# A change to a kernel

A Trainium2 kernel in raw Bass. Each change is traced through the code before it is run; then its result is given, and at the end why.

## The inputs

From the reference program:

~~~python
D_MODEL = 2048
BATCH = 1
SEQ = 256
DEPTH = 1
DEC_BATCH = 8
DEC_SEQ = 8
PAST_LEN = 1024
PAGE_SIZE = 128
HEAD_DIM = 64
A_HEADS = 16
A_PATTERNS = ((128, 1), (512, 4), (2048, 16))
A_WIN = max(w for w, _ in A_PATTERNS)
B_HEADS = 16
B_KV_HEADS = 2
B_GROUP = B_HEADS // B_KV_HEADS
B_WIN = 128
A_WIDTH = A_HEADS * HEAD_DIM
B_WIDTH = B_HEADS * HEAD_DIM
B_KV_WIDTH = B_KV_HEADS * HEAD_DIM
MIX_WIDTH = A_WIDTH + B_WIDTH
IN_WIDTH = 3 * A_WIDTH + B_WIDTH + 2 * B_KV_WIDTH
ATTN_SCALE = HEAD_DIM ** -0.5
N_BUCKETS = 32
MAX_EXACT = N_BUCKETS // 2
MAX_DISTANCE = A_WIN
MEM_LEN = 256
MEM_HEADS = 4
MEM_HEAD_DIM = 128
MEM_WIDTH = MEM_HEADS * MEM_HEAD_DIM
PEER_HEADS = 8
PEER_NKEYS = 128
PEER_EXPERTS = PEER_NKEYS * PEER_NKEYS
PEER_DKEY = 256
PEER_TOPK = 16
TOKEN_BLOCK = 128
BLK = 128
EPS = 1e-6
kernel_name = "hybrid_dilated_swa_peer_decoder_step"
~~~

The reference program's inputs, by name, type and shape:

~~~text
x_prompt: float32 [1, 256, 2048]
x_sample: float32 [8, 8, 2048]
cache_a_k: float32 [1, 8, 1024, 16, 64]
cache_a_v: float32 [1, 8, 1024, 16, 64]
cache_b_k: float32 [1, 8, 128, 2, 64]
cache_b_v: float32 [1, 8, 128, 2, 64]
cache_mem_k: float32 [1, 8, 256, 4, 128]
cache_mem_v: float32 [1, 8, 256, 4, 128]
mem_prompt: float32 [1, 256, 2048]
ln_mix: float32 [1, 2048]
w_in: float32 [1, 2048, 4352]
ln_a_out: float32 [1, 1024]
ln_b_out: float32 [1, 1024]
w_out: float32 [1, 2048, 2048]
b_sinks: float32 [1, 16]
rel_bias: float32 [32, 32]
ln_cross: float32 [1, 2048]
ln_mem: float32 [1, 2048]
w_cq: float32 [1, 2048, 512]
w_ckv: float32 [1, 2048, 1024]
w_co: float32 [1, 512, 2048]
ln_ffn: float32 [1, 2048]
w_pq: float32 [1, 2048, 2048]
sub_keys_1: float32 [1, 128, 128]
sub_keys_2: float32 [1, 128, 128]
expert_u: float32 [1, 16384, 2048]
expert_v: float32 [1, 16384, 2048]
ln_final: float32 [2048]
~~~

## The kernel

This version passes the check below. Parts that the changes do not touch are left out, as marked.

~~~python
import math
from contextlib import ExitStack
import numpy as np
import concourse.bass as bass
from concourse import mybir
F32 = mybir.dt.float32
U32 = mybir.dt.uint32
ALU = mybir.AluOpType
ACT = mybir.ActivationFunctionType
AX_X = mybir.AxisListType.X
P = 128
D = 2048
KT = D // P
NP_TOK, NS_TOK = 256, 64
NT = NP_TOK + NS_TOK
REQ, QPR = 8, 8
HEADS, DH = 16, 64
SCALE = DH ** -0.5
PAST = 1024
MEM, MEM_HEADS, MEM_DH = 256, 4, 128
MEM_SCALE = MEM_DH ** -0.5
EPS = 1e-6
NEG = -1e30
T_QA, T_KA, T_QB, T_KB, T_VA, T_VB, T_IN = 0, 8, 16, 24, 25, 33, 34
VW = 9 * P
USED = 768
FIRST = 256
NEWK = NS_TOK
SW = NEWK + USED
WIN = 15 * QPR
C_MEM, C_IN, C_OUT, C_CQ, C_CO, C_PQ, C_END = 0, 8, 42, 58, 62, 66, 82
WR_N = 4
PH, PK, NKEY = 8, 16, 128
SLOTS = PH * PK
W_IN, W_OUT, W_CQ, W_CO, W_PQ, W_END = 8, 42, 58, 62, 78, 94
RING = 4
def build(nc, d):
    with ExitStack() as ctx:
        def sem(name):
            return ctx.enter_context(nc.semaphore(name))
        def region(name, words):
            return ctx.enter_context(nc.sbuf_tensor(name, [P, words], F32))
        CST = region("CST", 776)
        XT = region("XT", KT * NT)
        WR = region("WR", WR_N * D)
        HT = region("HT", KT * NT)
        QK = region("QK", T_IN * NT)
        VO = region("VO", 3 * VW + KT * NT)
        KV = region("KV", 8 * SW + 6 * 1024)
        VB = region("VB", REQ * P)
        cst_at = [0]
        def const(n):
            cst_at[0] += n
            return CST[:, cst_at[0] - n:cst_at[0]]
        ident, ones = const(P), const(P)
        gains = const(5 * KT)
        G_MIX, G_MEM, G_CROSS, G_FFN, G_AB = (gains[:, i * KT:(i + 1) * KT] for i in range(5))
        sink_prompt, sink_sample = const(HEADS), const(1)
        iota16 = const(PK)
        pair_sel = const(64)
        sub_keys = const(2 * NKEY)
        n_host_const = cst_at[0]
        eps = const(1)
        stat = const(80)
# ... lines 65 to 67 left out
        VT = VO[:, 0:3 * VW].rearrange("p (t w) -> p t w", t=3)
        OT = VO[:, 3 * VW:3 * VW + KT * NT]
# ... lines 70 to 80 left out
        VTF = QK[:, T_VA * NT:T_IN * NT]
# ... lines 82 to 107 left out
        qp = QK[:, 0:KT * 384].rearrange("p (f t) -> p f t", f=KT)
# ... lines 109 to 117 left out
        exp_f = tk[:, 1536:1792]
        eidx_f = tk[:, 1792:1920]
        gexp = [g.rearrange("p (h k) -> p h k", h=PH) for g in (tk[:, 1920:2048], VB[:, 768:896], VB[:, 896:1024])]
        eidx = tk[:, 2048:2432].bitcast(U32).rearrange("p (t s) -> p t s", t=3)
        gate = VB[:, 0:384].rearrange("p (t s) -> p t s", t=3)
        dots = VB[:, 384:768].rearrange("p (t s) -> p t s", t=3)
        pair_gate, pair_idx = tk[:, 2432:2496], tk[:, 2496:2560].bitcast(U32)
        h_tok = [VO[:, t * D:(t + 1) * D] for t in range(3)]
        g_row = VO[:, 3 * D:4 * D]
        u_ring = [KV[:, r * D:(r + 1) * D] for r in range(RING)]
        v_ring = [WR[:, r * D:(r + 1) * D] for r in range(RING)]
        diag = [HT[:, r * P:(r + 1) * P] for r in range(RING)]
        bank = [ctx.enter_context(nc.psum_tensor(f"bank{i}", [P, 512], F32))[:, :] for i in range(4)]
        big = ctx.enter_context(nc.psum_tensor("big", [P, 2048], F32))[:, :]
        bank += [big[:, i * 512:(i + 1) * 512] for i in range(4)]
        s_const, s_memx, s_x, s_tab = sem("consts_in"), sem("mem_in"), sem("x_in"), sem("tables_in")
        s_mask, s_kb, s_vb = sem("mask_in"), sem("kb_in"), sem("vb_in")
        s_w = [sem(f"chunk_in{i}") for i in range(WR_N)]
        s_used = sem("chunk_used")
        s_eps = sem("eps_set")
        s_sq, s_sqadd, s_ss = sem("squares"), sem("squares_added"), sem("square_sums")
        s_rms, s_rs, s_h = sem("rms"), sem("inv_rms"), sem("normed")
        s_ev = sem("evacuated")
        s_memout, s_memev = sem("mem_out"), sem("mem_kept")
        s_bias, s_biasev = sem("bias_ready"), sem("bias_kept")
        s_vt, s_vtev = sem("values_turned"), sem("values_kept")
        s_qz, s_qapart, s_padz = sem("q_zero"), sem("q_apart"), sem("rows_zero")
# ... lines 145 to 153 left out
        s_sP, s_sPev = sem("s_pair_turned"), sem("s_kept")
        s_km = [sem("mem_cache_in0"), sem("mem_cache_in1")]
        s_cS, s_cmax, s_cexp, s_cnrm = sem("c_scores"), sem("c_max"), sem("c_exp"), sem("c_normed")
        s_cT, s_cTev, s_cO, s_cOev = sem("c_turned"), sem("c_turned_kept"), sem("c_out"), sem("c_kept")
        s_cpad = sem("c_pads")
        s_xt, s_xsq, s_xrms, s_ht = sem("x_turned"), sem("x_sq"), sem("x_rms"), sem("h_tok")
        s_grow, s_dup = sem("gain_row_in"), sem("h_dup")
        s_sc, s_scev = sem("k_scores"), sem("k_scores_kept")
        s_dv, s_gx, s_gxe, s_idx = sem("dve_chain"), sem("gate_diff"), sem("gate_exp"), sem("experts_chosen")
        s_ug = [sem(f"u_in{r}") for r in range(RING)]
        s_vg = [sem(f"v_in{r}") for r in range(RING)]
        s_udot, s_gelu, s_coef, s_dg, s_vmm = sem("u_dots"), sem("gelu"), sem("coefs"), sem("diags"), sem("v_added")
        s_res = sem("residual_in_acc")
        s_fsq, s_frms, s_y = sem("y_sq"), sem("y_rms"), sem("y_ready")
        s_ac = sem("act_chain")
        s_attout = sem("attention_outputs")
        s_copy, s_out = sem("cache_copied"), sem("outputs")
        def chunk_wait(eng, c):
            eng.wait_ge(s_w[c % WR_N], 16 * (c // WR_N + 1))
        block = ctx.enter_context(nc.Block())
        N_NORM = {"mem": 0, "mix": 1, "group": 2, "cross": 3, "ffn": 4}
        N_SUM = {"mem": 0, "mix": 1, "group": 2, "cross": 4, "ffn": 5}
        @block.sync
        def _(sp):
            sp.dma_start(mem_x, d["memT"]).then_inc(s_memx, 16)
            sp.dma_start(CST[:, 0:n_host_const], d["consts"]).then_inc(s_const, 16)
            for c in range(WR_N):
                sp.dma_start(WR[:, c * D:(c + 1) * D], d["wall"][c]).then_inc(s_w[c], 16)
            sp.dma_start(XT[:, :], d["xT"]).then_inc(s_x, 16)
            sp.dma_start(tab[:, 0:n_tab], d["tables"]).then_inc(s_tab, 16)
            for c in range(WR_N, C_IN):
                sp.wait_ge(s_used, c - WR_N + 1)
                sp.dma_start(WR[:, (c % WR_N) * D:(c % WR_N + 1) * D], d["wall"][c]).then_inc(s_w[c % WR_N], 16)
            with sp.Fori(0, 8) as i:
                for r in range(WR_N):
                    sp.wait_ge(s_used, i * WR_N + (C_IN + r - WR_N + 1))
                    sp.dma_start(WR[:, r * D:(r + 1) * D], d["wall"][bass.ds(i * WR_N + (C_IN + r), 1)].rearrange("o p w -> (o p) w")).then_inc(s_w[r], 16)
                    for name in ("ka", "va"):
                        src = d[name + "_flat"][bass.ds(i * WR_N + r, 1)].rearrange("o p w -> (o p) w")
                        dst = d[name + "_out"][bass.ds(i * WR_N + r, 1)].rearrange("o p w -> (o p) w")
                        sp.dma_start(dst, src).then_inc(s_copy, 16)
            for c in (C_OUT - 2, C_OUT - 1):
                sp.wait_ge(s_used, c - WR_N + 1)
                sp.dma_start(WR[:, (c % WR_N) * D:(c % WR_N + 1) * D], d["wall"][c]).then_inc(s_w[c % WR_N], 16)
            sp.wait_ge(s_ev, T_IN)
            sp.dma_start(d["kaT_new"], QK[:, T_KA * NT:T_QB * NT]).then_inc(s_attout, 16)
            sp.dma_start(d["kbT_new"], QK[:, T_KB * NT:T_VA * NT]).then_inc(s_attout, 16)
            sp.wait_ge(s_vtev, 9)
            sp.dma_start(d["v_new"], VO[:, 0:2 * VW]).then_inc(s_attout, 16)
            sp.dma_start(d["v_new_s"], VO[0:NS_TOK, 2 * VW:3 * VW]).then_inc(s_attout, 16)
            sp.wait_ge(s_kb, 16)
            sp.dma_start(d["kb_out"], HT[:, 4080:5104]).then_inc(s_attout, 16)
            sp.wait_ge(s_vb, 16)
            sp.dma_start(d["vb_out"], VB[:, :]).then_inc(s_attout, 16)
            sp.wait_ge(s_max, HEADS)
            with sp.Fori(0, (C_PQ - C_OUT) // WR_N) as i:
                for r in range(WR_N):
                    slot = (C_OUT + r) % WR_N
                    sp.wait_ge(s_used, i * WR_N + (C_OUT + r - WR_N + 1))
                    sp.dma_start(WR[:, slot * D:(slot + 1) * D], d["wall"][bass.ds(i * WR_N + (C_OUT + r), 1)].rearrange("o p w -> (o p) w")).then_inc(s_w[slot], 16)
            for c in range(C_PQ, C_PQ + WR_N):
                sp.wait_ge(s_used, W_CO + 4 * (c - C_PQ + 1))
                sp.dma_start(WR[:, (c % WR_N) * D:(c % WR_N + 1) * D], d["wall"][c]).then_inc(s_w[c % WR_N], 16)
            with sp.Fori(0, (C_END - C_PQ) // WR_N - 1) as i:
                for r in range(WR_N):
                    slot = (C_PQ + r) % WR_N
                    sp.wait_ge(s_used, i * WR_N + (W_PQ + r + 1))
                    sp.dma_start(WR[:, slot * D:(slot + 1) * D], d["wall"][bass.ds(i * WR_N + (C_PQ + WR_N + r), 1)].rearrange("o p w -> (o p) w")).then_inc(s_w[slot], 16)
            sp.wait_ge(s_cOev, 10)
            sp.wait_ge(s_h, 16 * 5)
            sp.dma_start(g_row, d["ffn_row"].partition_broadcast(P)).then_inc(s_grow, 16)
            sp.wait_ge(s_ht, 3)
            sp.dma_start(h_tok[2][64:128, :], h_tok[2][0:64, :]).then_inc(s_dup, 16)
            sp.dma_start(g_row, d["fin_row"].partition_broadcast(P)).then_inc(s_grow, 16)
            for t in range(3):
                sp.wait_ge(s_y, t + 1)
                n = P if t < 2 else NS_TOK
                sp.dma_start(d["y"][t * P:t * P + n, :], h_tok[t][0:n, :]).then_inc(s_out, 16)
            sp.wait_ge(s_copy, 2 * 32 * 16)
            sp.wait_ge(s_attout, 6 * 16)
            sp.wait_ge(s_memout, 2 * 16)
            sp.wait_ge(s_out, 3 * 16)
        @block.gpsimd
        def _(pool):
            nc.gpsimd.memset(eps, EPS).then_inc(s_eps, 1)
            pool.dma_start(VB[:, :], d["vb"]).then_inc(s_vb, 16)
            pool.wait_ge(s_memout, 32)
            for k in range(6):
                pool.dma_start(vr[k], d["va"][0, FIRST + k * P:FIRST + (k + 1) * P, :]).then_inc(s_vr[k], 16)
            for j in range(8):
                pool.dma_start(kr[j][:, NEWK:SW], d["kaT"][0, j, :, FIRST:PAST]).then_inc(s_kr[j], 16)
            pool.wait_ge(s_used, W_OUT)
            pool.dma_start(kbT, d["kbT"].rearrange("p (n u) -> p n u", n=REQ)).then_inc(s_kb, 16)
            pool.dma_start(head_mask, d["head_mask"]).then_inc(s_mask, 16)
            for b in (qpad_a[0], qpad_a[1], qpad_b[0], qpad_b[1]):
                nc.gpsimd.memset(b, 0.0).then_inc(s_zero, 1)
            for n in range(1, REQ):
                for j in range(8):
                    pool.wait_ge(s_krused, 8 * (n - 1) + j + 1)
                    pool.dma_start(kr[j][:, NEWK:SW], d["kaT"][n, j, :, FIRST:PAST]).then_inc(s_kr[j], 16)
                for k in range(6):
                    pool.wait_ge(s_vrused, 6 * (n - 1) + k + 1)
                    pool.dma_start(vr[k], d["va"][n, FIRST + k * P:FIRST + (k + 1) * P, :]).then_inc(s_vr[k], 16)
            pool.wait_ge(s_vrused, 6 * REQ)
            for g in range(2):
                if g == 1:
                    pool.wait_ge(s_sPev, 4 * REQ)
                    pool.wait_ge(s_attout, 6 * 16)
                pool.dma_start(km[g].rearrange("p (n w) -> p n w", n=4), d["kmT"][4 * g:4 * g + 4].rearrange("n p w -> p n w")).then_inc(s_km[g], 16)
                pool.dma_start(vm[g].rearrange("p (n w) -> p n w", n=4), d["vm"][4 * g:4 * g + 4].rearrange("n p w -> p n w")).then_inc(s_km[g], 16)
                if g == 0:
                    pool.dma_start(km_p, d["mk_out"]).then_inc(s_km[g], 16)
                    pool.dma_start(vm_p, d["mv_out"]).then_inc(s_km[g], 16)
            def rows(ring, sems, table, idx, n):
                nc.gpsimd.indirect_dma_start(ring[n % RING], None, table, bass.IndirectOffsetOnAxis(idx, 0)).then_inc(sems[n % RING], 16)
            def column(n):
                return eidx[:, n // SLOTS, n % SLOTS:n % SLOTS + 1] if n < 2 * SLOTS else pair_idx[:, n - 2 * SLOTS:n - 2 * SLOTS + 1]
            def u_rows(n):
                pool.wait_ge(s_idx, min(n // SLOTS, 2) + 1)
                if n >= RING:
                    pool.wait_ge(s_udot, n - RING + 1)
                rows(u_ring, s_ug, d["expert_u"], column(n), n)
            def v_rows(n):
                if n >= RING:
                    pool.wait_ge(s_vmm, n + 1)
                rows(v_ring, s_vg, d["expert_v"], column(n), n)
            pool.wait_ge(s_cOev, 10)
            for n in range(SLOTS):
                u_rows(n)
            pool.wait_ge(s_used, W_END)
            nu, nv, n_all = SLOTS, 0, 2 * SLOTS + SLOTS // 2
            lead = 28
            while nv < n_all:
                v_rows(nv)
                nv += 1
                if nv > lead and nu < n_all:
                    u_rows(nu)
                    nu += 1
                if nv == SLOTS:
                    while nu < 2 * SLOTS:
                        u_rows(nu)
                        nu += 1
        @block.scalar
        def _(act):
            nac = [0]
            def link(ins):
                nac[0] += 1
                ins.then_inc(s_ac, 1)
                act.wait_ge(s_ac, nac[0])
            def squares(which, x, width):
                u = N_NORM[which]
                for k in range(KT):
                    if u or k >= 4:
                        act.wait_ge(s_sqadd, 16 * u + k - 3)
                    nc.scalar.activation(sq[:, (k % 4) * NT:(k % 4) * NT + width], x[:, k * width:(k + 1) * width], ACT.Square).then_inc(s_sq, 1)
            def squares_of_stream(which, at):
                u = N_NORM[which]
                for k in range(4):
                    act.wait_ge(s_ev, at + k + 1)
                    act.wait_ge(s_sqadd, 16 * u + k - 3)
                    nc.scalar.activation(sq[:, k * NT:(k + 1) * NT], XT[:, k * NT:(k + 1) * NT], ACT.Square).then_inc(s_sq, 1)
                with act.Fori(1, 4) as i:
                    for r in range(4):
                        act.wait_ge(s_ev, i * 4 + (at + r + 1))
                        act.wait_ge(s_sqadd, i * 4 + (16 * u + r - 3))
                        nc.scalar.activation(sq[:, r * NT:(r + 1) * NT], XT[:, bass.ds(i * (4 * NT) + r * NT, NT)], ACT.Square).then_inc(s_sq, 1)
            def roots(which, width, groups=1):
                before = N_SUM[which]
                for g in range(groups):
                    act.wait_ge(s_ss, before + g + 1)
                    if before + g > 0:
                        act.wait_ge(s_rs, before + g)
                    nc.scalar.activation(rms[:, 0:width], bank[2 + g][:, 0:width], ACT.Sqrt, bias=eps, scale=float(groups) / D).then_inc(s_rms, 1)
            act.wait_ge(s_eps, 1)
            act.wait_ge(s_memx, 16)
# ... lines 329 to 349 left out
            def split_q(p):
                if p == 0:
                    act.wait_ge(s_qz, 1)
                else:
                    act.wait_ge(s_S, p)
                for s in range(2):
                    rows = slice(64 * s, 64 * s + 64)
                    q = QK[rows, ((T_QB if p >= 8 else T_QA) + p % 8) * NT:][:, 0:NP_TOK]
                    ins = nc.scalar.activation(q_apart[rows, s, :], q, ACT.Copy)
                ins.then_inc(s_qapart, 1)
# ... lines 360 to 371 left out
            def turned_p(p):
                for s in range(2):
                    act.wait_ge(s_T, 2 * p + s + 1)
                    if p:
                        act.wait_ge(s_O, 2 * p + s - 1)
                    nc.scalar.activation(probsT_p[:, s, :], bank[s][:, 0:384], ACT.Copy).then_inc(s_Tev, 1)
            split_q(0)
            for it in range(HEADS + 1):
# ... lines 380 to 385 left out
            for n in range(REQ):
                b = 16 + 8 * (n % 2)
                act.wait_ge(s_smax, 2 * n + 1)
                nc.scalar.activation(s_a, s_a, ACT.Exp, bias=stat[:, b:b + 1], scale=1.0, accum_out=stat[:, b + 2:b + 3]).then_inc(s_sexp, 1)
                act.wait_ge(s_smax, 2 * n + 2)
                nc.scalar.activation(s_b, s_b, ACT.Exp, bias=stat[:, b + 1:b + 2], scale=1.0, accum_out=stat[:, b + 3:b + 4])
                nc.scalar.activation(stat[:, b + 4:b + 5], stat[:, b + 1:b + 2], ACT.Exp, bias=sink_sample, scale=1.0).then_inc(s_sexp, 1)
                act.wait_ge(s_sT, 3 * n + 1)
                nc.scalar.activation(pT_a[0:NEWK, 0:P], bank[2][0:NEWK, 0:P], ACT.Copy)
                nc.scalar.activation(pT_a[:, P:384], bank[2][:, P:384], ACT.Copy).then_inc(s_sTev, 1)
                act.wait_ge(s_sT, 3 * n + 2)
                nc.scalar.activation(pT_a[:, 384:896], bank[3][:, 0:512], ACT.Copy).then_inc(s_sTev, 1)
                act.wait_ge(s_sT, 3 * n + 3)
                nc.scalar.activation(pT_b[:, 0:P], bank[7][:, 256:384], ACT.Copy)
                nc.scalar.activation(pT_b[0:NEWK, P:2 * P], bank[7][0:NEWK, 384:512], ACT.Copy).then_inc(s_sTev, 1)
            act.wait_ge(s_attout, 6 * 16)
            act.wait_ge(s_sPev, 4 * REQ)
# ... lines 403 to 406 left out
            def exp_c(u):
                act.wait_ge(s_cmax, u + 1)
                if u >= 2:
                    act.wait_ge(s_cT, u - 1)
                nb = u % 2
                nc.scalar.activation(probs_c[:, nb, :], bank[3 + nb][:, 0:256], ACT.Exp, bias=stat[:, 64 + nb:65 + nb], scale=MEM_SCALE, accum_out=stat[:, 66 + nb:67 + nb]).then_inc(s_cexp, 1)
            def turned_c(u):
                act.wait_ge(s_cT, u + 1)
                if u >= 2:
                    act.wait_ge(s_cO, u - 1)
                nc.scalar.activation(probsT_c[:, u % 2, :], bank[5][:, 0:256], ACT.Copy).then_inc(s_cTev, 1)
            for it in range(11):
                if it < 10:
                    exp_c(it)
                if it >= 1:
                    turned_c(it - 1)
            squares_of_stream("ffn", T_IN + KT + 4)
            roots("ffn", NT)
            for t in range(3):
                m = P if t < 2 else NS_TOK
                act.wait_ge(s_xt, t + 1)
                if t == 0:
                    act.wait_ge(s_h, 80)
                link(nc.scalar.activation(h_tok[t][0:m, :], big[0:m, :], ACT.Square, accum_out=stat[0:m, 30 + t:31 + t]))
                nc.scalar.activation(stat[0:m, 33 + t:34 + t], stat[0:m, 30 + t:31 + t], ACT.Sqrt, bias=eps[0:m, :], scale=1.0 / D).then_inc(s_xrms, 1)
            def gate_exp(t):
                act.wait_ge(s_gx, t + 1)
                nc.scalar.activation(gexp[t], gexp[t], ACT.Exp).then_inc(s_gxe, 1)
            def gelu(t):
                n = SLOTS if t < 2 else SLOTS // 2
                act.wait_ge(s_udot, min((t + 1) * SLOTS, 2 * SLOTS + SLOTS // 2))
                nc.scalar.activation(dots[:, t, 0:n], dots[:, t, 0:n], ACT.Gelu).then_inc(s_gelu, 1)
            def diagonals(t):
                n = SLOTS if t < 2 else SLOTS // 2
                src, w = (ident, P) if t < 2 else (pair_sel, 64)
                act.wait_ge(s_coef, t + 1)
                with act.Fori(0, n // RING) as i:
                    for r in range(RING):
                        act.wait_ge(s_vmm, i * RING + (t * SLOTS + r + 1))
                        nc.scalar.activation(diag[r][:, 0:w], src, ACT.Copy, scale=dots[:, t, bass.ds(i * RING + r, 1)]).then_inc(s_dg, 1)
            def finish(t):
                m = P if t < 2 else NS_TOK
                act.wait_ge(s_vmm, min((t + 1) * SLOTS, 2 * SLOTS + SLOTS // 2) + RING)
                link(nc.scalar.activation(h_tok[t][0:m, :], big[0:m, :], ACT.Square, accum_out=stat[0:m, 40 + t:41 + t]))
                nc.scalar.activation(stat[0:m, 43 + t:44 + t], stat[0:m, 40 + t:41 + t], ACT.Sqrt, bias=eps[0:m, :], scale=1.0 / D).then_inc(s_frms, 1)
            for t in range(3):
                gate_exp(t)
                if t:
                    finish(t - 1)
                gelu(t)
                diagonals(t)
            finish(2)
        @block.vector
        def _(dve):
            ndv = [0]
            def link(ins):
                ndv[0] += 1
                ins.then_inc(s_dv, 1)
                dve.wait_ge(s_dv, ndv[0])
            def add_square(u, k, width, per=KT):
                a, q = acc[k // per], sq[:, (k % 4) * NT:(k % 4) * NT + width]
                dve.wait_ge(s_sq, 16 * u + k + 1)
                if k % per == 0:
                    nc.vector.tensor_copy(a[:, 0:width], q).then_inc(s_sqadd, 1)
                else:
                    dve.wait_ge(s_sqadd, 16 * u + k)
                    nc.vector.tensor_tensor(a[:, 0:width], a[:, 0:width], q, ALU.add).then_inc(s_sqadd, 1)
            def norm(which, x, gain, out, width, groups=1, added=False):
                base = N_SUM[which]
                u = N_NORM[which]
                if not added:
                    for k in range(KT):
                        add_square(u, k, width, KT // groups)
                per = KT // groups
                for g in range(groups):
                    dve.wait_ge(s_rms, base + g + 1)
                    nc.vector.reciprocal(rs[:, 0:width], rms[:, 0:width]).then_inc(s_rs, 1)
                    dve.wait_ge(s_rs, base + g + 1)
                    for k in range(g * per, (g + 1) * per):
                        nc.vector.scalar_tensor_tensor(out=out[:, k * width:(k + 1) * width], in0=x[:, k * width:(k + 1) * width],
                                                       scalar=gain[:, k:k + 1], in1=rs[:, 0:width], op0=ALU.mult, op1=ALU.mult).then_inc(s_h, 1)
                    dve.wait_ge(s_h, 16 * u + (g + 1) * per)
            dve.wait_ge(s_const, 16)
            norm("mem", mem_x, G_MEM, mem_x, MEM)
            norm("mix", XT, G_MIX, HT, NT)
            dve.wait_ge(s_used, W_IN)
            with dve.Fori(0, 8) as i:
                for r in range(4):
                    dve.wait_ge(s_used, i * 4 + (W_IN + r + 1))
                    nc.vector.tensor_scalar(QK[:, bass.ds(i * (4 * NT) + r * NT, NT)], bank[r % 2][:, 0:NT], 1.0, None, ALU.mult).then_inc(s_ev, 1)
            for f in (T_IN - 2, T_IN - 1):
                dve.wait_ge(s_used, W_IN + f + 1)
                nc.vector.tensor_scalar(QK[:, f * NT:(f + 1) * NT], bank[f % 2][:, 0:NT], 1.0, None, ALU.mult).then_inc(s_ev, 1)
            dve.wait_ge(s_ev, T_IN)
            for n in range(16):
                dve.wait_ge(s_bias, n + 1)
# ... lines 503 to 517 left out
            def mark(ins):
                ndv[0] += 1
                ins.then_inc(s_dv, 1)
                return ndv[0]
            def by_block(a):
                return a.rearrange("p (s q) -> p s q", s=2)
# ... lines 524 to 565 left out
            def out_p(p):
                for s in range(2):
                    dve.wait_ge(s_O, 2 * p + s + 1)
                    nc.vector.tensor_copy(OT[64 * s:64 * s + 64, p * NT:p * NT + NP_TOK], bank[2 + s][0:64, 0:256]).then_inc(s_Oev, 1)
# ... lines 570 to 624 left out
            def keep_s(n):
                dve.wait_ge(s_sP, n + 1)
                t0 = NP_TOK + QPR * n
                for m in range(2):
                    for s in range(2):
                        dst = OT[64 * s:64 * s + 64, m * 8 * NT:(m + 1) * 8 * NT].rearrange("p (j t) -> p j t", t=NT)[:, :, t0:t0 + QPR]
                        src = bank[7][64 * m:64 * m + 64, 128 + 64 * s:192 + 64 * s].rearrange("p (j q) -> p j q", q=QPR)
                        nc.vector.tensor_copy(dst, src).then_inc(s_sPev, 1)
# ... lines 633 to 672 left out
            def pads_c(g):
                if g:
                    dve.wait_ge(s_cS, 9)
                for h in range(4):
                    dst = qpad_c.rearrange("p (n h c) -> p n h c", n=4, h=4)[:, :, h, 0:QPR]
                    src = qc[:, h, NP_TOK + 32 * g:NP_TOK + 32 * g + 32].rearrange("p (n q) -> p n q", q=QPR)
                    nc.vector.tensor_copy(dst, src).then_inc(s_cpad, 1)
            def max_c(u):
                nb = u % 2
                dve.wait_ge(s_cS, u + 1)
                if u:
                    dve.wait_ge(s_cmax, u)
                link(nc.vector.tensor_reduce(stat[:, 56:57], bank[3 + nb][:, 0:256], AX_X, ALU.max))
                nc.vector.tensor_scalar(stat[:, 64 + nb:65 + nb], stat[:, 56:57], -MEM_SCALE, None, ALU.mult).then_inc(s_cmax, 1)
            def norm_c(u):
                nb = u % 2
                dve.wait_ge(s_cexp, u + 1)
                link(nc.vector.reciprocal(stat[:, 68 + nb:69 + nb], stat[:, 66 + nb:67 + nb]))
                nc.vector.tensor_scalar(probs_c[:, nb, :], probs_c[:, nb, :], stat[:, 68 + nb:69 + nb], None, ALU.mult).then_inc(s_cnrm, 1)
            def out_c(u):
                dve.wait_ge(s_cO, u + 1)
# ... lines 694 to 707 left out
                if 1 <= it <= 10:
                    norm_c(it - 1)
                if it >= 2:
                    out_c(it - 2)
                if it == 8:
                    pads_c(1)
            add_to_stream(T_IN + KT + 4, N_NORM["ffn"])
            norm("ffn", XT, G_FFN, HT, NT, added=True)
            for f in range(KT):
                dve.wait_ge(s_used, W_PQ + f + 1)
                nc.vector.tensor_copy(qp[:, f, 0:NT], bank[f % 2][:, 0:NT])
                nc.vector.tensor_copy(qp[:, f, NT:384], bank[f % 2][:, NP_TOK:NT]).then_inc(s_ev, 1)
            dve.wait_ge(s_grow, 16)
            for t in range(3):
                m = P if t < 2 else NS_TOK
                dve.wait_ge(s_xrms, t + 1)
                link(nc.vector.reciprocal(stat[0:m, 36 + t:37 + t], stat[0:m, 33 + t:34 + t]))
                nc.vector.scalar_tensor_tensor(out=h_tok[t][0:m, :], in0=big[0:m, :], scalar=stat[0:m, 36 + t:37 + t], in1=g_row[0:m, :], op0=ALU.mult, op1=ALU.mult).then_inc(s_ht, 1)
            def top_k(src, values, indices, n):
                for half in range(2):
                    o = slice(8 * half, 8 * half + 8)
                    for x in range(n):
                        ins = nc.vector.max(values(x)[:, o], src(x))
                    link(ins)
                    for x in range(n):
                        ins = nc.vector.max_index(indices(x)[:, o], values(x)[:, o], src(x))
                    link(ins)
                    if half == 0:
                        for x in range(n):
                            ins = nc.vector.match_replace(src(x), values(x)[:, o], src(x), -3e38)
                        link(ins)
            def choose(t):
                dve.wait_ge(s_sc, t + 1)
                for q in range(4):
                    ins = nc.vector.tensor_copy(sc[:, q * 512:(q + 1) * 512], bank[q])
                ins.then_inc(s_scev, 1)
                dve.wait_ge(s_scev, t + 1)
                top_k(lambda x: sc[:, x * P:(x + 1) * P], lambda x: top_v[:, x // 2, x % 2, :], lambda x: top_i[:, x // 2, x % 2, :], 2 * PH)
                nc.vector.tensor_copy(top_f, top_i)
                cand = sc.rearrange("p (h i j) -> p h i j", h=PH, i=PK)
                link(nc.vector.tensor_tensor(cand, top_v[:, :, 0, :].unsqueeze(3).broadcast_to([P, PH, PK, PK]), top_v[:, :, 1, :].unsqueeze(2).broadcast_to([P, PH, PK, PK]), ALU.add))
                top_k(lambda h: sc[:, h * 256:(h + 1) * 256], lambda h: best[:, h, :], lambda h: pos[:, h, :], PH)
                nc.vector.tensor_scalar(pos_i[:, 0:SLOTS], pos.rearrange("p h k -> p (h k)"), 4, None, ALU.logical_shift_right)
                link(nc.vector.tensor_scalar(pos_i[:, SLOTS:2 * SLOTS], pos.rearrange("p h k -> p (h k)"), 15, None, ALU.bitwise_and))
                link(nc.vector.tensor_copy(pos_f, pos_i))
                nc.vector.tensor_tensor(gexp[t], best, best[:, :, 0:1].broadcast_to([P, PH, PK]), ALU.subtract).then_inc(s_gx, 1)
                oh = sc.rearrange("p (s i) -> p s i", i=PK)
                oh4 = sc.rearrange("p (h k i) -> p h k i", h=PH, k=PK)
                for z in range(2):
                    link(nc.vector.tensor_tensor(oh, pos_f[:, z * SLOTS:(z + 1) * SLOTS].unsqueeze(2).broadcast_to([P, SLOTS, PK]), iota16.unsqueeze(1).broadcast_to([P, SLOTS, PK]), ALU.is_equal))
                    link(nc.vector.tensor_tensor(oh4, oh4, top_f[:, :, z, :].unsqueeze(2).broadcast_to([P, PH, PK, PK]), ALU.mult))
                    link(nc.vector.tensor_reduce(exp_f[:, z * SLOTS:(z + 1) * SLOTS], oh, AX_X, ALU.add))
                link(nc.vector.scalar_tensor_tensor(out=eidx_f, in0=exp_f[:, 0:SLOTS], scalar=float(NKEY), in1=exp_f[:, SLOTS:2 * SLOTS], op0=ALU.mult, op1=ALU.add))
                if t < 2:
                    nc.vector.tensor_copy(eidx[:, t, :], eidx_f).then_inc(s_idx, 1)
                else:
                    link(nc.vector.tensor_copy(eidx[:, t, :], eidx_f))
                    for s in range(2):
                        rows = slice(64 * s, 64 * s + 64)
                        ins = nc.vector.tensor_copy(pair_idx[rows, :], eidx[rows, 2, 64 * s:64 * s + 64])
                    ins.then_inc(s_idx, 1)
            def weigh(t):
                dve.wait_ge(s_gxe, t + 1)
                link(nc.vector.tensor_reduce(stat[:, 60:68], gexp[t], AX_X, ALU.add))
                link(nc.vector.reciprocal(stat[:, 68:76], stat[:, 60:68]))
                link(nc.vector.tensor_tensor(gate[:, t, :].rearrange("p (h k) -> p h k", h=PH), gexp[t], stat[:, 68:76].unsqueeze(2).broadcast_to([P, PH, PK]), ALU.mult))
                if t == 2:
                    for s in range(2):
                        rows = slice(64 * s, 64 * s + 64)
                        link(nc.vector.tensor_copy(pair_gate[rows, :], gate[rows, 2, 64 * s:64 * s + 64]))
            def u_dots(t):
                n = SLOTS if t < 2 else SLOTS // 2
                if t == 2:
                    dve.wait_ge(s_dup, 16)
                with dve.Fori(0, n // RING) as i:
                    for r in range(RING):
                        dve.wait_ge(s_ug[r], i * 16 + 16 * (t * SLOTS // RING + 1))
                        nc.vector.scalar_tensor_tensor(out=u_ring[r], in0=u_ring[r], scalar=1.0, in1=h_tok[t], op0=ALU.mult, op1=ALU.mult,
                                                       accum_out=dots[:, t, bass.ds(i * RING + r, 1)]).then_inc(s_udot, 1)
            def coefs(t):
                n = SLOTS if t < 2 else SLOTS // 2
                dve.wait_ge(s_gelu, t + 1)
                g = gate[:, t, :] if t < 2 else pair_gate
                nc.vector.tensor_tensor(dots[:, t, 0:n], dots[:, t, 0:n], g, ALU.mult).then_inc(s_coef, 1)
            def finish(t):
                m = P if t < 2 else NS_TOK
                dve.wait_ge(s_frms, t + 1)
                link(nc.vector.reciprocal(stat[0:m, 46 + t:47 + t], stat[0:m, 43 + t:44 + t]))
                nc.vector.scalar_tensor_tensor(out=h_tok[t][0:m, :], in0=big[0:m, :], scalar=stat[0:m, 46 + t:47 + t], in1=g_row[0:m, :], op0=ALU.mult, op1=ALU.mult).then_inc(s_y, 1)
            dve.wait_ge(s_ht, 3)
            choose(0)
            weigh(0)
            u_dots(0)
            coefs(0)
            choose(1)
            choose(2)
            u_dots(1)
            weigh(1)
            dve.wait_ge(s_grow, 32)
            finish(0)
            coefs(1)
            u_dots(2)
            weigh(2)
            finish(1)
            coefs(2)
            finish(2)
        @block.tensor
        def _(pe):
            def mm(out, lhsT, rhs, start=True, stop=True):
                return nc.tensor.matmul(out, lhsT, rhs, start=start, stop=stop, skip_group_check=True)
            def norm(which, width, groups=1):
                before = N_SUM[which]
                for g in range(groups):
                    if before and g == 0:
                        pe.wait_ge(s_rms, before)
                    pe.wait_ge(s_sqadd, 16 * N_NORM[which] + (g + 1) * KT // groups)
                    mm(bank[2 + g][:, 0:width], ones, acc[g][:, 0:width]).then_inc(s_ss, 1)
            pe.wait_ge(s_const, 16)
            norm("mem", MEM)
# ... lines 827 to 846 left out
            def project(slot, x, b, normed=None):
                for k in range(KT):
                    if normed is not None:
                        pe.wait_ge(s_h, normed + k + 1)
                    ins = mm(bank[b][:, 0:NT], WR[:, slot * D + k * P:slot * D + (k + 1) * P], x[:, k * NT:(k + 1) * NT], start=(k == 0), stop=(k == KT - 1))
                return ins
            def tile(slot, x, b, arrived, free, normed=None):
                pe.wait_ge(s_w[slot], arrived)
                if free is not None:
                    pe.wait_ge(s_ev, free)
                project(slot, x, b, normed).then_inc(s_used, 1)
            pe.wait_ge(s_memev, 4)
# ... lines 859 to 903 left out
            def turn_p(p):
                for s in range(2):
                    pe.wait_ge(s_nrm, 2 * p + s + 1)
                    if p:
                        pe.wait_ge(s_Tev, 2 * p + s - 1)
                    for b in range(3):
                        ins = nc.tensor.transpose(bank[s][:, b * P:(b + 1) * P], probs_p[:, p % 2, s, b * P:(b + 1) * P], ident)
                    ins.then_inc(s_T, 1)
# ... lines 912 to 973 left out
            def pair_s(n):
                pe.wait_ge(s_sOev, n + 1)
                if n:
                    pe.wait_ge(s_sPev, 4 * n)
                nc.tensor.transpose(bank[7][:, 128:256], o_pair, ident).then_inc(s_sP, 1)
# ... lines 979 to 988 left out
            def stream_tiles(x, at, c_at, normed):
                for r in range(4):
                    tile((c_at + r) % 4, x, r % 2, 16 * ((c_at + r) // 4 + 1), at + r - 1, None if r else normed)
                with pe.Fori(1, 4) as i:
                    for r in range(4):
                        tile((c_at + r) % 4, x, r % 2, i * 16 + 16 * ((c_at + r) // 4 + 1), i * 4 + (at + r - 1))
# ... lines 995 to 1019 left out
            def turn_c(u):
                pe.wait_ge(s_cnrm, u + 1)
                if u:
                    pe.wait_ge(s_cTev, u)
                for b in range(2):
                    ins = nc.tensor.transpose(bank[5][:, b * P:(b + 1) * P], probs_c[:, u % 2, b * P:(b + 1) * P], ident)
                ins.then_inc(s_cT, 1)
# ... lines 1027 to 1050 left out
            for f in range(KT):
                c = C_CO + f // 4
                chunk_wait(pe, c)
                if f >= 2:
                    pe.wait_ge(s_ev, at + f - 1)
                for k in range(4):
                    w = WR[:, (c % 4) * D + (f % 4) * 512 + k * P:][:, 0:P]
                    ins = mm(bank[f % 2][:, 0:NT], w, oc[:, k, :], start=(k == 0), stop=(k == 3))
                ins.then_inc(s_used, 1)
            at += KT
            norm("ffn", NT)
            stream_tiles(HT, at, C_PQ, 64)
            at += KT
            for t in range(3):
                m = P if t < 2 else NS_TOK
                if t:
                    pe.wait_ge(s_ht, t)
                for k in range(KT):
                    ins = nc.tensor.transpose(big[0:m, k * P:(k + 1) * P], XT[:, k * NT + t * P:k * NT + t * P + m], ident)
                ins.then_inc(s_xt, 1)
            pe.wait_ge(s_ev, at)
            for t in range(3):
                if t:
                    pe.wait_ge(s_scev, t)
                for x in range(2 * PH):
                    ins = mm(bank[x // 4][:, (x % 4) * P:(x % 4 + 1) * P], qp[:, x, t * P:(t + 1) * P], sub_keys[:, (x % 2) * NKEY:(x % 2 + 1) * NKEY])
                ins.then_inc(s_sc, 1)
            pe.sem_inc(s_vmm, RING)
            for t in range(3):
                m = P if t < 2 else NS_TOK
                n = SLOTS if t < 2 else SLOTS // 2
                pe.wait_ge(*((s_y, t) if t else (s_ht, 3)))
                for k in range(KT):
                    mm(big[0:m, k * P:(k + 1) * P], XT[:, k * NT + t * P:k * NT + t * P + m], ident, start=(k % 4 == 0), stop=False)
                with pe.Fori(0, n // RING) as i:
                    for r in range(RING):
                        pe.wait_ge(s_vg[r], i * 16 + 16 * (t * SLOTS // RING + 1))
                        pe.wait_ge(s_dg, i * RING + (t * SLOTS + r + 1))
                        for q in range(4):
                            ins = mm(big[0:m, q * 512:(q + 1) * 512], diag[r][:, 0:m], v_ring[r][:, q * 512:(q + 1) * 512], start=False, stop=False)
                        ins.then_inc(s_vmm, 1)
def bucket(dist):
    dist = np.maximum(np.asarray(dist), 0)
    ratio = np.log(np.maximum(dist, 1) / 16) / math.log(2048 / 16)
    large = np.minimum(16 + (ratio * 16).astype(np.int32), 31)
    return np.where(dist < 16, dist, large).astype(np.int32)
def one_hot(dist, mixer, masked=None):
    dist = np.asarray(dist)
    out = np.zeros((32,) + dist.shape, np.float32)
    b = bucket(dist)
    assert b.max() < 30
    np.put_along_axis(out, b[None], 1.0, axis=0)
    held_a = (dist <= 128).astype(int) + ((dist % 4 == 0) & (dist <= 512)) + (dist % 16 == 0)
# ... lines 1104 to 1110 left out
def kernel(**inputs):
# ... lines 1112 to 1115 left out
    def tiles(a):
        return a.T.reshape(-1, P, a.shape[0]).transpose(1, 0, 2).reshape(P, -1)
    pair = np.arange(1024).reshape(2, 8, 64).transpose(1, 0, 2).ravel()
    at = np.arange(512).reshape(32, 2, 8)
    key_order = np.concatenate([at[:, 1].ravel(), at[:, 0].ravel(), np.arange(512, PAST)])
    def chunks(w):
        return w.reshape(-1, P, w.shape[1] // P, P).transpose(2, 1, 0, 3).reshape(w.shape[1] // P, P, -1)
# ... lines 1123 to 1134 left out
    def gain(g):
        return g.reshape(KT, P).T
# ... lines 1137 to 1140 left out
        np.eye(P, dtype=f32), np.ones((P, P), f32), *gains, np.broadcast_to(sinks, (P, HEADS)),
# ... lines 1142 to 1186 left out
    d = {k: nc.dram_tensor(k, v.shape, mybir.dt.from_np(v.dtype), kind="ExternalInput").ap() for k, v in arrays.items()}
    d |= {k: nc.dram_tensor(k, s, F32, kind="ExternalOutput").ap() for k, s in outs.items()}
# ... lines 1189 to 1203 left out
    def sampled(old, new, drop):
        return np.concatenate([old[:, drop:], new[NP_TOK:].reshape(REQ, QPR, *new.shape[1:])], axis=1)[None]
# ... lines 1206 to 1213 left out
~~~

## The check

Each version is built for the chip and then run in the instruction-level simulator with its race detector on. The run must end, and the outputs must be finite and agree with the reference within bounds. A version can fail by a data race, a semaphore race, a deadlock, NaN or inf, wrong values, a read of memory that it has not written, or a refusal by the build. The simulator fills memory that was never written with NaN and refuses most reads of bytes that still belong to an earlier tile. The race detector takes semaphore waits and drains, with what follows from them, as order. Queue order serves between TensorE's matmuls and transposes, except in the row-tile case below; on another engine it does not order a compute instruction's write after an earlier compute instruction's read, whatever the distance. It also counts as data races, when nothing orders them, two engines on one PSUM bank and 32-partition quadrant, reads included; two matmuls from different row tiles of one tiling mode into one bank and quadrant; and two Pool instructions in which different Q7 cores both read or both write the same 16 partitions, the cores being counted from each operand's start partition. A wait on an engine's compute instruction covers its earlier compute instructions. Most reads of SBUF or PSUM bytes last written under another tensor's name are refused, padding included.

## Change 1, to the kernel above

~~~diff
--- before.py
+++ after.py
@@ -34,6 +34,12 @@
 SLOTS = PH * PK
 W_IN, W_OUT, W_CQ, W_CO, W_PQ, W_END = 8, 42, 58, 62, 78, 94
 RING = 4
+ROWS = (SLOTS, SLOTS, SLOTS // 2)
+SHARED_FROM = (SLOTS, SLOTS // 2, 0)
+def on_vector(t, s):
+    return s >= SHARED_FROM[t] and s % RING == RING - 1
+def rows_added(t, s, vector):
+    return sum(on_vector(u, v) == vector for u in range(t + 1) for v in range(ROWS[u] if u < t else s))
 def build(nc, d):
     with ExitStack() as ctx:
         def sem(name):
@@ -127,9 +133,10 @@
         u_ring = [KV[:, r * D:(r + 1) * D] for r in range(RING)]
         v_ring = [WR[:, r * D:(r + 1) * D] for r in range(RING)]
         diag = [HT[:, r * P:(r + 1) * P] for r in range(RING)]
-        bank = [ctx.enter_context(nc.psum_tensor(f"bank{i}", [P, 512], F32))[:, :] for i in range(4)]
+        low = ctx.enter_context(nc.psum_tensor("low", [P, 2048], F32))[:, :]
         big = ctx.enter_context(nc.psum_tensor("big", [P, 2048], F32))[:, :]
-        bank += [big[:, i * 512:(i + 1) * 512] for i in range(4)]
+        bank = [half[:, i * 512:(i + 1) * 512] for half in (low, big) for i in range(4)]
+        y_acc = [big, low, big]
         s_const, s_memx, s_x, s_tab = sem("consts_in"), sem("mem_in"), sem("x_in"), sem("tables_in")
         s_mask, s_kb, s_vb = sem("mask_in"), sem("kb_in"), sem("vb_in")
         s_w = [sem(f"chunk_in{i}") for i in range(WR_N)]
@@ -163,7 +170,7 @@
         s_ug = [sem(f"u_in{r}") for r in range(RING)]
         s_vg = [sem(f"v_in{r}") for r in range(RING)]
         s_udot, s_gelu, s_coef, s_dg, s_vmm = sem("u_dots"), sem("gelu"), sem("coefs"), sem("diags"), sem("v_added")
-        s_res = sem("residual_in_acc")
+        s_vsum, s_vall = sem("v_summed"), sem("tile_complete")
         s_fsq, s_frms, s_y = sem("y_sq"), sem("y_rms"), sem("y_ready")
         s_ac = sem("act_chain")
         s_attout = sem("attention_outputs")
@@ -275,7 +282,11 @@
                 rows(u_ring, s_ug, d["expert_u"], column(n), n)
             def v_rows(n):
                 if n >= RING:
-                    pool.wait_ge(s_vmm, n + 1)
+                    t, s = (n - RING) // SLOTS, (n - RING) % SLOTS
+                    if on_vector(t, s):
+                        pool.wait_ge(s_vsum, rows_added(t, s, True) + 1)
+                    else:
+                        pool.wait_ge(s_vmm, RING + rows_added(t, s, False) + 1)
                 rows(v_ring, s_vg, d["expert_v"], column(n), n)
             pool.wait_ge(s_cOev, 10)
             for n in range(SLOTS):
@@ -422,6 +433,9 @@
                     turned_c(it - 1)
             squares_of_stream("ffn", T_IN + KT + 4)
             roots("ffn", NT)
+            def gate_exp(t):
+                act.wait_ge(s_gx, t + 1)
+                nc.scalar.activation(gexp[t], gexp[t], ACT.Exp).then_inc(s_gxe, 1)
             for t in range(3):
                 m = P if t < 2 else NS_TOK
                 act.wait_ge(s_xt, t + 1)
@@ -429,32 +443,37 @@
                     act.wait_ge(s_h, 80)
                 link(nc.scalar.activation(h_tok[t][0:m, :], big[0:m, :], ACT.Square, accum_out=stat[0:m, 30 + t:31 + t]))
                 nc.scalar.activation(stat[0:m, 33 + t:34 + t], stat[0:m, 30 + t:31 + t], ACT.Sqrt, bias=eps[0:m, :], scale=1.0 / D).then_inc(s_xrms, 1)
-            def gate_exp(t):
-                act.wait_ge(s_gx, t + 1)
-                nc.scalar.activation(gexp[t], gexp[t], ACT.Exp).then_inc(s_gxe, 1)
             def gelu(t):
                 n = SLOTS if t < 2 else SLOTS // 2
                 act.wait_ge(s_udot, min((t + 1) * SLOTS, 2 * SLOTS + SLOTS // 2))
                 nc.scalar.activation(dots[:, t, 0:n], dots[:, t, 0:n], ACT.Gelu).then_inc(s_gelu, 1)
             def diagonals(t):
-                n = SLOTS if t < 2 else SLOTS // 2
                 src, w = (ident, P) if t < 2 else (pair_sel, 64)
                 act.wait_ge(s_coef, t + 1)
-                with act.Fori(0, n // RING) as i:
-                    for r in range(RING):
-                        act.wait_ge(s_vmm, i * RING + (t * SLOTS + r + 1))
-                        nc.scalar.activation(diag[r][:, 0:w], src, ACT.Copy, scale=dots[:, t, bass.ds(i * RING + r, 1)]).then_inc(s_dg, 1)
+                for lo, hi, per in ((0, SHARED_FROM[t], RING), (SHARED_FROM[t], ROWS[t], RING - 1)):
+                    if lo == hi:
+                        continue
+                    at = rows_added(t, lo, False)
+                    with act.Fori(0, (hi - lo) // RING) as i:
+                        for r in range(per):
+                            act.wait_ge(s_vmm, i * per + (RING + at + r + 1 - per))
+                            nc.scalar.activation(diag[r][:, 0:w], src, ACT.Copy, scale=dots[:, t, bass.ds(i * RING + (lo + r), 1)]).then_inc(s_dg, 1)
             def finish(t):
                 m = P if t < 2 else NS_TOK
-                act.wait_ge(s_vmm, min((t + 1) * SLOTS, 2 * SLOTS + SLOTS // 2) + RING)
-                link(nc.scalar.activation(h_tok[t][0:m, :], big[0:m, :], ACT.Square, accum_out=stat[0:m, 40 + t:41 + t]))
+                act.wait_ge(s_vall, t + 1)
+                link(nc.scalar.activation(h_tok[t][0:m, :], y_acc[t][0:m, :], ACT.Square, accum_out=stat[0:m, 40 + t:41 + t]))
                 nc.scalar.activation(stat[0:m, 43 + t:44 + t], stat[0:m, 40 + t:41 + t], ACT.Sqrt, bias=eps[0:m, :], scale=1.0 / D).then_inc(s_frms, 1)
-            for t in range(3):
-                gate_exp(t)
-                if t:
-                    finish(t - 1)
-                gelu(t)
-                diagonals(t)
+            gate_exp(0)
+            gelu(0)
+            diagonals(0)
+            gate_exp(1)
+            gelu(1)
+            finish(0)
+            diagonals(1)
+            gate_exp(2)
+            gelu(2)
+            finish(1)
+            diagonals(2)
             finish(2)
         @block.vector
         def _(dve):
@@ -717,12 +736,13 @@
                 dve.wait_ge(s_used, W_PQ + f + 1)
                 nc.vector.tensor_copy(qp[:, f, 0:NT], bank[f % 2][:, 0:NT])
                 nc.vector.tensor_copy(qp[:, f, NT:384], bank[f % 2][:, NP_TOK:NT]).then_inc(s_ev, 1)
-            dve.wait_ge(s_grow, 16)
-            for t in range(3):
-                m = P if t < 2 else NS_TOK
-                dve.wait_ge(s_xrms, t + 1)
-                link(nc.vector.reciprocal(stat[0:m, 36 + t:37 + t], stat[0:m, 33 + t:34 + t]))
-                nc.vector.scalar_tensor_tensor(out=h_tok[t][0:m, :], in0=big[0:m, :], scalar=stat[0:m, 36 + t:37 + t], in1=g_row[0:m, :], op0=ALU.mult, op1=ALU.mult).then_inc(s_ht, 1)
+            def token_major():
+                dve.wait_ge(s_grow, 16)
+                for t in range(3):
+                    m = P if t < 2 else NS_TOK
+                    dve.wait_ge(s_xrms, t + 1)
+                    link(nc.vector.reciprocal(stat[0:m, 36 + t:37 + t], stat[0:m, 33 + t:34 + t]))
+                    nc.vector.scalar_tensor_tensor(out=h_tok[t][0:m, :], in0=big[0:m, :], scalar=stat[0:m, 36 + t:37 + t], in1=g_row[0:m, :], op0=ALU.mult, op1=ALU.mult).then_inc(s_ht, 1)
             def top_k(src, values, indices, n):
                 for half in range(2):
                     o = slice(8 * half, 8 * half + 8)
@@ -789,14 +809,26 @@
                 dve.wait_ge(s_gelu, t + 1)
                 g = gate[:, t, :] if t < 2 else pair_gate
                 nc.vector.tensor_tensor(dots[:, t, 0:n], dots[:, t, 0:n], g, ALU.mult).then_inc(s_coef, 1)
+            def v_share(t):
+                for s in range(SHARED_FROM[t] + RING - 1, ROWS[t], RING):
+                    n = rows_added(t, s, True)
+                    dve.wait_ge(s_vg[RING - 1], 16 * ((t * SLOTS + s) // RING + 1))
+                    if s < SHARED_FROM[t] + RING:
+                        if t == 1:
+                            dve.wait_ge(s_coef, 2)
+                        nc.vector.tensor_scalar(h_tok[t], v_ring[RING - 1], dots[:, t, s:s + 1], None, ALU.mult).then_inc(s_vsum, 1)
+                    else:
+                        dve.wait_ge(s_vsum, n)
+                        nc.vector.scalar_tensor_tensor(out=h_tok[t], in0=v_ring[RING - 1], scalar=dots[:, t, s:s + 1], in1=h_tok[t], op0=ALU.mult, op1=ALU.add).then_inc(s_vsum, 1)
             def finish(t):
                 m = P if t < 2 else NS_TOK
                 dve.wait_ge(s_frms, t + 1)
                 link(nc.vector.reciprocal(stat[0:m, 46 + t:47 + t], stat[0:m, 43 + t:44 + t]))
-                nc.vector.scalar_tensor_tensor(out=h_tok[t][0:m, :], in0=big[0:m, :], scalar=stat[0:m, 46 + t:47 + t], in1=g_row[0:m, :], op0=ALU.mult, op1=ALU.mult).then_inc(s_y, 1)
+                nc.vector.scalar_tensor_tensor(out=h_tok[t][0:m, :], in0=y_acc[t][0:m, :], scalar=stat[0:m, 46 + t:47 + t], in1=g_row[0:m, :], op0=ALU.mult, op1=ALU.mult).then_inc(s_y, 1)
+            choose(0)
+            token_major()
+            weigh(0)
             dve.wait_ge(s_ht, 3)
-            choose(0)
-            weigh(0)
             u_dots(0)
             coefs(0)
             choose(1)
@@ -804,12 +836,15 @@
             u_dots(1)
             weigh(1)
             dve.wait_ge(s_grow, 32)
+            coefs(1)
             finish(0)
-            coefs(1)
             u_dots(2)
             weigh(2)
+            coefs(2)
+            v_share(1)
             finish(1)
-            coefs(2)
+            dve.wait_ge(s_coef, 3)
+            v_share(2)
             finish(2)
         @block.tensor
         def _(pe):
@@ -1061,6 +1096,14 @@
             norm("ffn", NT)
             stream_tiles(HT, at, C_PQ, 64)
             at += KT
+            def scores(t):
+                if t:
+                    pe.wait_ge(s_scev, t)
+                for x in range(2 * PH):
+                    ins = mm(bank[x // 4][:, (x % 4) * P:(x % 4 + 1) * P], qp[:, x, t * P:(t + 1) * P], sub_keys[:, (x % 2) * NKEY:(x % 2 + 1) * NKEY])
+                ins.then_inc(s_sc, 1)
+            pe.wait_ge(s_ev, at)
+            scores(0)
             for t in range(3):
                 m = P if t < 2 else NS_TOK
                 if t:
@@ -1068,27 +1111,38 @@
                 for k in range(KT):
                     ins = nc.tensor.transpose(big[0:m, k * P:(k + 1) * P], XT[:, k * NT + t * P:k * NT + t * P + m], ident)
                 ins.then_inc(s_xt, 1)
-            pe.wait_ge(s_ev, at)
-            for t in range(3):
-                if t:
-                    pe.wait_ge(s_scev, t)
-                for x in range(2 * PH):
-                    ins = mm(bank[x // 4][:, (x % 4) * P:(x % 4 + 1) * P], qp[:, x, t * P:(t + 1) * P], sub_keys[:, (x % 2) * NKEY:(x % 2 + 1) * NKEY])
-                ins.then_inc(s_sc, 1)
+            scores(1)
+            scores(2)
             pe.sem_inc(s_vmm, RING)
             for t in range(3):
                 m = P if t < 2 else NS_TOK
-                n = SLOTS if t < 2 else SLOTS // 2
-                pe.wait_ge(*((s_y, t) if t else (s_ht, 3)))
+                if t == 0:
+                    pe.wait_ge(s_ht, 3)
+                elif t == 1:
+                    pe.wait_ge(s_scev, 3)
+                else:
+                    pe.wait_ge(s_y, 1)
+                acc_t = y_acc[t][0:m, :]
                 for k in range(KT):
-                    mm(big[0:m, k * P:(k + 1) * P], XT[:, k * NT + t * P:k * NT + t * P + m], ident, start=(k % 4 == 0), stop=False)
-                with pe.Fori(0, n // RING) as i:
-                    for r in range(RING):
-                        pe.wait_ge(s_vg[r], i * 16 + 16 * (t * SLOTS // RING + 1))
-                        pe.wait_ge(s_dg, i * RING + (t * SLOTS + r + 1))
-                        for q in range(4):
-                            ins = mm(big[0:m, q * 512:(q + 1) * 512], diag[r][:, 0:m], v_ring[r][:, q * 512:(q + 1) * 512], start=False, stop=False)
-                        ins.then_inc(s_vmm, 1)
+                    ins = mm(acc_t[:, k * P:(k + 1) * P], XT[:, k * NT + t * P:k * NT + t * P + m], ident, start=(k % 4 == 0), stop=False)
+                for lo, hi, per in ((0, SHARED_FROM[t], RING), (SHARED_FROM[t], ROWS[t], RING - 1)):
+                    if lo == hi:
+                        continue
+                    at = rows_added(t, lo, False)
+                    with pe.Fori(0, (hi - lo) // RING) as i:
+                        for r in range(per):
+                            pe.wait_ge(s_vg[r], i * 16 + 16 * ((t * SLOTS + lo) // RING + 1))
+                            pe.wait_ge(s_dg, i * per + (at + r + 1))
+                            for q in range(4):
+                                ins = mm(acc_t[:, q * 512:(q + 1) * 512], diag[r][:, 0:m], v_ring[r][:, q * 512:(q + 1) * 512], start=False, stop=False)
+                            ins.then_inc(s_vmm, 1)
+                if t:
+                    pe.wait_ge(s_vsum, rows_added(t, ROWS[t], True))
+                    for q in range(4):
+                        ins = mm(acc_t[:, q * 512:(q + 1) * 512], (ident if t < 2 else pair_sel), h_tok[t][:, q * 512:(q + 1) * 512], start=False, stop=True)
+                    ins.then_inc(s_vall, 1)
+                else:
+                    pe.sem_inc(s_vall, 1)
 def bucket(dist):
     dist = np.maximum(np.asarray(dist), 0)
     ratio = np.log(np.maximum(dist, 1) / 16) / math.log(2048 / 16)
~~~

### Trace

**Step 1. Hunks in order.**
- New helpers `ROWS=(128,128,64)`, `SHARED_FROM=(128,64,0)`, `on_vector`, `rows_added`.
- PSUM: `bank0..3` become one tensor `low`; `y_acc=[big, low, big]`.
- `s_res` goes; `s_vsum` and `s_vall` come.
- Pool `v_rows` waits on `s_vsum` or `s_vmm` according to the row that last used the slot.
- ACT: `gate_exp` is moved in the text. `diagonals` is in two segments with 4 or 3 rows a trip. `finish` waits `s_vall` and reads `y_acc[t]`. The order of calls is written out.
- DVE: `token_major` now follows `choose(0)`; new `v_share`; `coefs(1)` precedes `finish(0)`; `v_share(1)` and `v_share(2)` come late.
- PE: `scores(0)` precedes the transposes. The accumulation goes to `y_acc[t]`, with a last matmul from `h_tok[t]` for t=1 and 2 and `pe.sem_inc(s_vall, 1)` for t=0.

**Step 2. Row counts.** `on_vector` holds for no row of t=0, for s=67,71,...,127 of t=1 (16 rows) and for s=3,7,...,63 of t=2 (16 rows). `rows_added(.., False)` gives 128 at (1,0), 192 at (1,64), 240 at (2,0) and 288 at the end. `rows_added(.., True)` gives 16 after t=1 and 32 after t=2, the values that PE waits for.

**Step 3. Is a diagonal overwritten too early?** The wait is `i * per + (RING + at + r + 1 - per)`.
- t=0, i=0: r+1, met by the initial 4. Last trip, r=3: 128, so row 123 is done, the last user of `diag[3]`.
- t=1, second segment: i=0 waits 194+r. The last user of `diag[r]` is row (1,60+r), index 188+r, done at 193+r. At r=2 the wait is 196, index 191, an earlier row, so no cycle. i=1 waits 197+r, exactly row (1,64+r) done.
- t=2: i=0 waits 242+r; the last user is (1,124+r), index 237+r, done at 242+r.

The reuse holds, and `s_dg` counts the same rows on both sides.

**Step 4. Row arrivals.** On PE for (1,64): `16 * (192 // 4 + 1)` = 784. On DVE for s=67: `195 // 4 + 1` = 49, also 784. Each slot is refilled only after its consumer's increment, so two gathers never share a slot semaphore in flight.

**Step 5. The moved `choose(0)`.** PE runs `pe.wait_ge(s_ev, at)` and then `scores(0)` into `low`, while the transposes use `big`. `choose(0)` waits `s_sc`. `h_tok` and `g_row` lie in VO words 0 to 8191. Where `sc` and `tk` lie is in lines left out, so their overlap is not judged. `u_dots(0)` still follows `dve.wait_ge(s_ht, 3)`. `scores(1)` waits `s_scev` ≥ 1, which `choose(0)` gives without needing the transposes, so there is no cycle there.

**Step 6. Accumulators.** PE writes `low` for t=1 after `s_scev` ≥ 3, when the last scores are copied out. For t=2 it writes `big` after `s_y` ≥ 1, when DVE's `finish(0)` has read it. The new matmul reads `h_tok[t]` from SBUF against `ident` or `pair_sel`, legal operands, after `s_vsum`. `h_tok[t]` is already written under VO.

**Step 7. Does `pe.sem_inc(s_vall, 1)` for t=0 cover the last matmuls?** The old wait was `s_vmm` at 132. ACT's last `s_vmm` wait in `diagonals(0)` is 128, so rows 124 to 127 rest on the bare `sem_inc`. "PSUM — Partial Sum Buffer" of the Trainium skill says that an increment on a sequencer-only instruction is no completion signal. The check, though, says that a wait on an engine's compute instruction covers its earlier compute instructions, and whether that includes this `sem_inc` is not shown. A possible race on `big`, left open.

**Step 8. Tile 0 and the start of tile 1.** After `v_rows(28)`, Pool interleaves u rows from 128, which need `choose(1)`; DVE reaches that after `coefs(0)`. At nv=128 the u rows are topped up to 255. ACT does `gate_exp(1)`, `gelu(1)`, `finish(0)`, `diagonals(1)`. DVE does `weigh(1)`, `coefs(1)`, `finish(0)`, `u_dots(2)`. `diagonals(1)` needs `s_coef` ≥ 2, which `coefs(1)` gives. This moves.

**Step 9. u rows for tile 2.** From nv=129, Pool issues one u row after each v row: 256 after v row 128, up to 319 after v row 191. `v_rows(191)` waits for row 187 = (1,59), a PE row. So `u_dots(2)` completes without any vector row.

**Step 10. Who frees the first vector row?** `v_rows(199)` refills the slot of n-4=195, (1,67): `pool.wait_ge(s_vsum, 0 + 1)`. Only `v_share` increments `s_vsum`. DVE's order before it is `u_dots(2)`, `weigh(2)`, `coefs(2)`, `v_share(1)`.
- `weigh(2)` begins with `dve.wait_ge(s_gxe, 3)`, and `coefs(2)` with `dve.wait_ge(s_gelu, 3)`.
- On ACT these come from `gate_exp(2)` and `gelu(2)`, both written after `diagonals(1)`.

Can `diagonals(1)` finish without row 199?
- i=0: rows 64, 65, 66, waits 194 to 196, met.
- i=1: rows 68, 69, 70, waits 197 to 199, met once 64 to 66 are added. Their data are v rows 196 to 198, issued after the PE rows 192 to 194.
- i=2: rows 72, 73, 74, waits 200 to 202, met once 68 to 70 are added.
- i=3: waits `s_vmm` ≥ 203, that is row (1,72) added. PE needs `s_vg[0]` for v row 200, and Pool issues that only after `v_rows(199)`.

Pool stands at `s_vsum` ≥ 1, PE at `s_vg[0]` for row 200, ACT at `s_vmm` ≥ 203 in trip 3 of 16, and DVE at `s_gxe` ≥ 3. Each waits for the next: Pool for DVE, DVE for ACT, ACT for PE, PE for Pool.

**Step 11. Could something break the circle?** `s_gxe` has one producer, `gate_exp`, on ACT's in-order stream. Moving its definition earlier does not move the call. Besides `diagonals`, only `pe.sem_inc(s_vmm, RING)` and the matmuls touch `s_vmm`, and Step 3 already counts the 4. The ring of four slots holds no further row. No timing changes this.

**Step 12. Other places.** `v_share(1)` starts with `tensor_scalar` over all of `h_tok[1]`, its last u use being over; later trips wait `s_vsum` n. `h_tok[2]` gets its `s_dup` wait in `u_dots(2)`. `v_share(1)` is not reached.

**Step 13. Weighing.** The circle of Step 10 is certain on every schedule. The unordered read of `big` in Step 7 would come earlier in time, but rests on how the bare increment is counted. The forecast is a hang in tile 1 at v row 199, with a data race as the lesser alternative.

Verdict before the run: it deadlocks (chance of passing: 2 in 100).

### Result

The version failed with a data race.

~~~text
PsumBankConflict: PSUM bank conflict (core 0): Activation READ(big) and the earlier PE WRITE(big) both use PSUM bank 4, partitions 0-31, and nothing orders them: the earlier instruction is PE instruction #2752 and engine Activation is only synchronized with PE instructions through #2739.
Prior Instruction I-8796 :  PE Matmult wait:S[diags]>=R[PE_tmp_8793] out=[dt.float32@big_set:[[2048, 128], [1, 512]]] in=[dt.float32@WR_set+6144:[[8192, 128], [1, 512]], dt.float32@HT_set+384:[[5120, 128], [1, 128]]] start_tensor_calc=False stop_tensor_calc=False tile_size=(128, 128) tile_position=(0, 0) 
Current Instruction I-4150 : ACT Activation wait:S[tile_complete]>=1 out=[dt.float32@VO_set:[[8576, 128], [1, 2048]], dt.float32@CST_set+730:[[776, 128], [1, 1]]] in=[dt.float32@big_set:[[2048, 128], [1, 2048]], 0, 1, 0] func=ActivationFunctionType.Square  update:S[act_chain]++1
~~~

## Trying a fix

Step 7 found it: #2739 ends row 123, `s_vmm` 128; #2752 starts row 127's matmuls into bank 4, uncovered by `tile_complete`. ACT must wait for counted matmuls, `s_vmm` 132. Step 10's circle remains; `v_share(1)` must follow `u_dots(2)`, which frees Pool, and precede `weigh(2)`.

~~~diff
--- before.py
+++ after.py
@@ -461,5 +461,5 @@
             def finish(t):
                 m = P if t < 2 else NS_TOK
-                act.wait_ge(s_vall, t + 1)
+                act.wait_ge(*((s_vall, t) if t else (s_vmm, RING + SLOTS)))
                 link(nc.scalar.activation(h_tok[t][0:m, :], y_acc[t][0:m, :], ACT.Square, accum_out=stat[0:m, 40 + t:41 + t]))
                 nc.scalar.activation(stat[0:m, 43 + t:44 + t], stat[0:m, 40 + t:41 + t], ACT.Sqrt, bias=eps[0:m, :], scale=1.0 / D).then_inc(s_frms, 1)
@@ -840,7 +840,7 @@
             finish(0)
             u_dots(2)
+            v_share(1)
             weigh(2)
             coefs(2)
-            v_share(1)
             finish(1)
             dve.wait_ge(s_coef, 3)
@@ -1142,6 +1142,4 @@
                         ins = mm(acc_t[:, q * 512:(q + 1) * 512], (ident if t < 2 else pair_sel), h_tok[t][:, q * 512:(q + 1) * 512], start=False, stop=True)
                     ins.then_inc(s_vall, 1)
-                else:
-                    pe.sem_inc(s_vall, 1)
 def bucket(dist):
     dist = np.maximum(np.asarray(dist), 0)
~~~

Count 132 covers row 127's last matmul, and `s_vall` now reaches 1 and 2 for tiles 1 and 2, both from matmuls. `u_dots(2)` needs v rows only through 191; then `v_share(1)` frees the vector rows, `diagonals(1)` ends, and ACT reaches `gate_exp(2)` and `gelu(2)`. The `s_coef` waits still cover the overwritten `h_tok`. The risk is tile 2, which no run has reached, and overlaps in left-out lines. Chance of passing: 87 in 100.

The patched version passed the check.

The pass confirms both mends together: the counted wait for tile 0 and the end of the circle. No run tested either alone, and the patched version was not run on a chip. The patch cures both faults and keeps the row sharing. `weigh(2)` and `coefs(2)` now queue behind `v_share(1)`, an order that ACT's sequence, `diagonals(1)` before `gate_exp(2)` and `gelu(2)`, makes necessary. The forecast's "tile 2, which no run has reached" is too wide: `choose(2)` precedes `u_dots(1)`, which `gelu(1)` awaits before `finish(0)`.

## Why change 1 failed

The page "PSUM — Partial Sum Buffer" decides the race: a sequencer-only increment is no completion signal, and the message confirms that the check applies this to `pe.sem_inc`. Before the change, `finish(0)` waited for the last matmul's own increment.

The second fault's rule: the instruction that frees a ring slot must not queue behind work that needs rows gathered only after that slot is freed. Formerly PE freed every slot of the v ring, and once `u_dots(2)` was done no slot of tile 1 waited for DVE.

A chip is exposed to the race too: by the page the increment can fire with matmuls in flight, and a TensorE write against a ScalarE read of one bank and quadrant raises `PSUM_COLLISION`, mostly with wrong data read. Not run on a chip.

The trace in hindsight. Step 7 found the place and the rows, then left it open. It set "a wait on an engine's compute instruction covers its earlier compute instructions" against the skill page, without concluding that the sentence does not reach a bare `pe.sem_inc`, which is a sequencer instruction. The page it had cited decides the point.

Step 13 then ranked the hang first. ACT's printed order is `finish(0)` before `diagonals(1)`, while the circle of Step 10 needs trip 3 of `diagonals(1)`. The unordered read is met earlier on every schedule, as Step 13 itself says; it ranked the hang first because Step 7 had stayed open.

Step 10's circle recounts correctly, but the race stopped the first run, so the hang was not run. Step 11 says that besides `diagonals` only `pe.sem_inc(s_vmm, RING)` and the matmuls touch `s_vmm`. Pool's `v_rows` waits on it too, but does not raise it, so the circle stands.

To carry over. When a reader waits on a standalone `sem_inc` in place of an engine instruction's own increment, treat the earlier instructions that no other wait or drain covers as unordered with the reader. When two faults are found, rank them by which instruction is met first in the engine's program order or, across engines, through the waits.
